# Hybrid block: gated recurrence, top-256 sparse attention, memory attention and feed-forward

A Trainium2 kernel in Tile, and a series of changes to it. Each change is traced through the code, then its result is given.

The kernel runs one block on 1024 tokens of width 1024: a gated linear recurrence over four heads, sparse attention over at most 256 keys per query, attention over 256 memory rows, and a feed-forward part built from seven half-size products. Float32 operands are split into a float32r high part and a remainder, and matmuls on TensorE accumulate the partial products in PSUM banks drawn from four tags of two slots each. ScalarE and VectorE evacuate the banks, GpSimd shares elementwise work in SBUF, and `bisect` finds the threshold of each query in blocks 2 to 7 bit by bit before `sparse_attention` runs its four pipelined stages. Tiles of one tag share slots, so a new tile waits for the accesses of the tile before it in that slot. The ordering between engines comes from tracked reads and writes of the tiles.

## The inputs

The reference program's inputs, by name, type and shape:

~~~text
x: float32 [1, 1024, 1024]
mem: float32 [1, 256, 1024]
w_in: float32 [1, 1024, 3656]
w_out: float32 [1, 1024, 1024]
w_mem_kv: float32 [1, 1024, 512]
lb_logits: float32 [1, 512]
norm_mix: float32 [1, 1024]
norm_mem: float32 [1, 1024]
norm_ffn: float32 [1, 1024]
hg_out_gain: float32 [1, 128]
sa_q_gain: float32 [1, 64]
sa_k_gain: float32 [1, 64]
mem_q_gain: float32 [1, 64]
mem_k_gain: float32 [1, 64]
w_ffn_in: float32 [1, 1024, 5632]
w_ffn_out: float32 [1, 2816, 1024]
~~~

## The kernel

This version passes the check below. Parts that the changes do not touch are left out, as marked.

~~~python
from contextlib import ExitStack
import numpy as np
import concourse.bass as bass
import concourse.tile as tile
from concourse import mybir
from concourse._compat import with_exitstack
F32 = mybir.dt.float32
F32R = mybir.dt.float32r
BF16 = mybir.dt.bfloat16
I32 = mybir.dt.int32
U8 = mybir.dt.uint8
I8 = mybir.dt.int8
AF = mybir.ActivationFunctionType
ALU = mybir.AluOpType
AX = mybir.AxisListType
D = 1024
L = 1024
NMEM = 256
DFF = 2816
EPS = 1e-6
NEG = -1.0e30
TOPK = 256
GROUPS = (1,) * 22
IW_SCALE = 8 ** -0.5 * 64 ** -0.5
OFF_HQ, OFF_HF, OFF_HI, OFF_HG = 0, 512, 1024, 1536
OFF_SQ, OFF_SK, OFF_SV = 2048, 2304, 2560
OFF_IQ, OFF_IK, OFF_IW, OFF_MQ = 2816, 3328, 3392, 3400
C_ID, C_ONE, C_BLK2, C_TRI, C_END = 0, 128, 129, 131, 387
HELD = 832
V_MIX, V_MEM, V_FFN, V_HGO, V_SAQ, V_SAK, V_MQ, V_MK, V_LB, V_END = (
    0, 8, 16, 24, 25, 26, 27, 28, 29, 33)
@with_exitstack
def hybrid_block(ctx, tc, xT, memT, wch, wikw, wv, wkm, wvm, woa, wob, wfi, wfo,
                 vec, cst, lvl, out):
    nc = tc.nc
    V, S, G, T = nc.vector, nc.scalar, nc.gpsimd, nc.tensor
    cp = ctx.enter_context(tc.tile_pool(name="cp", bufs=1))
    hp = ctx.enter_context(tc.tile_pool(name="hp", bufs=1))
    mp = ctx.enter_context(tc.tile_pool(name="mp", bufs=1))
    xp = ctx.enter_context(tc.tile_pool(name="xp", bufs=1))
    wp = ctx.enter_context(tc.tile_pool(name="wp", bufs=4))
    tp = ctx.enter_context(tc.tile_pool(name="tp", bufs=4))
    np_ = ctx.enter_context(tc.tile_pool(name="np", bufs=2))
    pp = ctx.enter_context(tc.tile_pool(name="pp", bufs=2, space=bass.MemoryType.PSUM))
    cnt = [0]
    ph = ["pre"]
    def nm(p):
        cnt[0] += 1
        return f"{ph[0]}_{p}{cnt[0]}"
    def tmp(n=512):
        return tp.tile([128, n], F32, tag="tmp", name=nm("tmp"))
    def bank(tag):
        return pp.tile([128, 512], F32, tag=tag, name=nm(tag))
    def xt(i, shape, dt=F32):
        return xp.tile(shape, dt, tag=f"x{i}", name=nm(f"x{i}_"))
    def mt(i, shape=(128, 1024)):
        return mp.tile(list(shape), F32, tag=f"m{i}", name=nm(f"m{i}_"))
    def ht(p, k, hf):
        return hp.tile([128, 512], F32R, tag=f"h{p}{k}{hf}", name=nm("h"))
    def hs(hf):
        return slice(hf * 512, hf * 512 + 512)
    def bs(b):
        return slice(b * 128, b * 128 + 128)
    packs = cp.tile([128, HELD], F32, name="packs")
    used = [0]
    def held(*shape, dt=F32):
        n = int(np.prod(shape))
        v = packs[:, used[0]:used[0] + n]
        used[0] += n
        if dt != F32:
            v = v.bitcast(dt)
        if len(shape) > 1:
            ax = "abc"[:len(shape)]
            v = v.rearrange(f"p ({' '.join(ax)}) -> p {' '.join(ax)}", **dict(zip(ax, shape)))
        return v
# ... lines 76 to 78 left out
    QUARTERS = [slice(o, o + 32) for o in range(0, 128, 32)]
# ... lines 80 to 85 left out
    lo_engine = [G]
    def split(hi, lo, src, eng=None):
        S.activation(hi, src, AF.Copy)
        (eng or V).tensor_sub(lo, src, hi.bitcast(F32))
    def load_page(src, nk, m, dst=None):
        n = nk * m
        st = wp.tile([128, 1024], F32, tag="wst", name=nm("wst"), bufs=2)
# ... lines 93 to 95 left out
        for c0, c1 in ((0, k0 * m), (k0 * m, n)):
            hi = wp.tile([128, 512], F32R, tag="whi", name=nm("whi"))
            lo = wp.tile([128, 512], F32R, tag="wlo", name=nm("wlo"))
            split(hi[:, :c1 - c0], lo[:, :c1 - c0], st[:, c0:c1], lo_engine[0])
            parts.append((hi, lo))
        def w(p, k):
            t = parts[k // k0][p]
            return t[:, (k % k0) * m:(k % k0) * m + m]
        return w
    PASSES = ((0, 0), (0, 1), (1, 0))
    def narrow_rstd(dst, ss, n, w):
        abx = np_.tile([128, 3, 32], F32, tag="abx", name=nm("abx"))
        a, b, x = (abx[:, i, :w] for i in range(3))
        V.tensor_scalar(x, ss, 1.0 / n, EPS, op0=ALU.mult, op1=ALU.add)
        V.tensor_scalar(b.bitcast(I32), x.bitcast(I32), 1, None, op0=ALU.logical_shift_right)
        V.tensor_scalar(b.bitcast(I32), b.bitcast(I32), -1.0, float(0x5F3759DF),
                        op0=ALU.mult, op1=ALU.add)
        for i in range(4):
            V.scalar_tensor_tensor(a, b, -0.5, x, op0=ALU.mult, op1=ALU.mult)
            V.tensor_mul(a, a, b)
            V.scalar_tensor_tensor(dst if i == 3 else b, a, 1.5, b, op0=ALU.add, op1=ALU.mult)
    def scaled_rstd(ss, n, heads, r, r2):
        w = ss.shape[1]
        rk = np_.tile([128, 8], F32, tag="rk", name=nm("rk"))[:, :w]
        rv = lambda t: t.rearrange("p (a b) -> p a b", b=heads)
        wide = lambda t: t.unsqueeze(2).to_broadcast([128, w // heads, heads])
        V.tensor_mul(rv(rk), rv(ss), wide(r2))
        narrow_rstd(rk, rk, n, w)
        V.tensor_mul(rv(rk), rv(rk), wide(r))
        return rk
    def token_rows(ps, r, heads):
        n = ps.shape[1]
        rows = tmp(n)
        g = n // 128 * heads
        V.tensor_copy(rows.rearrange("p (g c) -> p g c", g=g),
                      r.unsqueeze(2).to_broadcast([128, g, 128 // heads]))
        for j in range(n // 128):
            T.matmul(ps[:, bs(j)], rows[:, bs(j)], ident, start=True, stop=True)
    def gained(hi, lo, src, g):
        S.activation(hi, src, AF.Copy, scale=g)
        V.scalar_tensor_tensor(lo, src, g, hi.bitcast(F32), op0=ALU.mult, op1=ALU.subtract)
    def proj(w, M, h, evac, nk=8, by_k=False):
        order = [(pw, p, k) for pw, p in PASSES for k in range(nk)]
        if by_k:
            order.sort(key=lambda t: t[2])
        for hf in range(2):
            ps = bank("mm")
            for i, (pw, p, k) in enumerate(order):
                T.matmul(ps[:M, :], w(pw, k), h[p][k][hf], start=i == 0,
                         stop=i == len(order) - 1)
            evac(ps, hf)
    def load_full(src, pages):
        st = wp.tile([128, 1024], F32, tag="wst", name=nm("wst"), bufs=2)
        nc.sync.dma_start(st, src)
        t = [xt(i, [128, 1024], F32R) for i in pages]
        split(t[0], t[1], st)
        return lambda p, k: t[p][:, bs(k)]
    def page(i):
        return load_page(wch[i], 8, 128)
# ... lines 155 to 159 left out
    H = [[[None, None] for _ in range(8)] for _ in range(2)]
    rn = held(8)
    rn2 = held(8)
    rrow = cp.tile([128, 1024], F32, name="rrow")
# ... lines 164 to 173 left out
    def squares(src, m, hf, acc):
        if m == 0:
            S.activation(acc, src, AF.Square)
        else:
            sq = tmp()[:, :acc.shape[1]]
            S.activation(sq, src, AF.Square)
            V.tensor_add(acc, acc, sq)
    def rms_rows(acc, hf):
        ss = bank("sm")
        for j in range(4):
            T.matmul(ss[:, j:j + 1], acc[:, bs(j)], one, start=True, stop=True)
        h4 = slice(4 * hf, 4 * hf + 4)
        narrow_rstd(rn[:, h4], ss[:, :4], D, 4)
        r = bank("sm")
        token_rows(r, rn[:, h4], 1)
        S.activation(rrow[:, hs(hf)], r, AF.Copy)
    ph[0] = "idx"
    def stack(st, ps, hf, rs, gain=None):
        o = slice(64 - rs.start, 128 - rs.start)
        if gain is None:
            S.activation(st[rs, hf], ps[rs], AF.Copy)
            V.tensor_sub(st[o, hf], ps[rs], st[rs, hf].bitcast(F32))
        else:
            g = vs[rs, gain:gain + 1]
            S.activation(st[rs, hf], ps[rs], AF.Copy, scale=g)
            V.scalar_tensor_tensor(st[o, hf], ps[rs], g, st[rs, hf].bitcast(F32),
                                   op0=ALU.mult, op1=ALU.subtract)
    ROWS = (slice(0, 64), slice(64, 128))
# ... lines 202 to 219 left out
    def evac_iq(t):
        def evac(ps, hf):
            for j in range(2):
                stack(iqs[t][j], ps, hf, ROWS[j])
        return evac
# ... lines 225 to 295 left out
    for tt in range(2):
        S.activation(vm[:, tt, :], acc[tt][:, :256], AF.Copy, scale=rm[:, tt:tt + 1])
    ph[0] = "idx"
    scp = {b: xt(i, [128, 1024]) for b, i in ((7, 13), (6, 14), (5, 15), (4, 16), (3, 17))}
    sc = {b: scp[b][:, :128 * (b + 1)] for b in scp}
    sc[2] = scp[4][:, 640:]
    waste = {V: scp[5][:, 768:].bitcast(I8), S: scp[3][:, 512:768].bitcast(I8),
             G: scp[3][:, 768:].bitcast(I8)}
    for t2 in range(4):
# ... lines 305 to 307 left out
        for b in range(2, 8):
            for j in range(2):
                h = 2 * t2 + j
                for c0 in range(0, 128 * (b + 1), 512):
                    c1 = min(128 * (b + 1), c0 + 512)
                    lg = bank(("lg", "rc")[j])
                    for p in range(2):
                        T.matmul(lg[:, :c1 - c0], iqs[t2 % 2][j][:, b // 4, bs(b % 4)], ik[p][:, c0:c1],
                                 start=p == 0, stop=p == 1)
                    rl = tmp()
                    S.activation(rl[:, :c1 - c0], lg[:, :c1 - c0], AF.Relu)
                    if h == 0:
                        V.tensor_scalar(sc[b][:, c0:c1], rl[:, :c1 - c0], iww[:, b, 0:1], None,
                                        op0=ALU.mult)
                    else:
                        V.scalar_tensor_tensor(sc[b][:, c0:c1], rl[:, :c1 - c0],
                                               iww[:, b, h:h + 1], sc[b][:, c0:c1],
                                               op0=ALU.mult, op1=ALU.add)
    for b in range(2, 8):
        V.tensor_add(sc[b][:, 128 * b:], sc[b][:, 128 * b:], tri[:, 128:256])
    ph[0] = "mat"
    def sums_q(ssq, ps, hf):
        sq = tmp()
        S.activation(sq, ps, AF.Square)
        pq = bank("sm")
        for j in range(4):
            T.matmul(pq[:, 2 * j:2 * j + 2], sq[:, bs(j)], blk2, start=True, stop=True)
        V.tensor_copy(ssq[:, 4 * hf:4 * hf + 4, :],
                      pq[:, :8].rearrange("p (a b) -> p a b", a=4))
    def q_scale():
        wide = lambda t: t.unsqueeze(2).to_broadcast([128, 8, 2])
        for m in range(2):
            V.tensor_mul(qrs[:, m], qsq[:, m], wide(rn2))
        flat = qrs.rearrange("p a b c -> p (a b c)")
        narrow_rstd(flat, flat, 64, 32)
        for m in range(2):
            V.scalar_tensor_tensor(qrs[:, m], qrs[:, m], 0.125, wide(rn), op0=ALU.mult,
                                   op1=ALU.mult)
    mqs = [xt(8 + h, [128, 2, 512], F32R) for h in range(4)]
    qsq = held(2, 8, 2)
    qrs = held(2, 8, 2)
    for m in range(2):
        def evac_mq(ps, hf, m=m):
            sums_q(qsq[:, m], ps, hf)
            for j in range(2):
                stack(mqs[2 * m + j], ps, hf, ROWS[j], V_MQ)
        proj(page(4 + m), 128, H, evac_mq)
    q_scale()
    M = [None] * 8
    M[6], M[7] = mt(6), mt(7)
    ph[0] = "hg"
    lbw = held(4, 5)
    lbl = vs[:, V_LB:V_LB + 4]
    V.tensor_copy(lbw[:, :, 0], lbl)
# ... lines 362 to 365 left out
    V.tensor_sub(lbw[:, :, 3], lbw[:, :, 2], lbw[:, :, 2])
    V.tensor_scalar(lbw[:, :, 4], lbw[:, :, 3], -1.0, 1.0, op0=ALU.mult, op1=ALU.add)
    Vh = [None] * 4
    heads = {}
    def token_major(g0):
        acc = [bank("lg"), bank("lg"), bank("sm"), bank("sm")]
        for g in range(2):
            w = load_page(wv[g0 + g], 4, 256)
            for tt in range(8):
                o = acc[tt // 2][:, 256 * (tt % 2):256 * (tt % 2) + 256]
                i = 0
                for pw, p in PASSES:
                    for k in range(4):
                        T.matmul(o, H[p][4 * g + k][tt // 4][:, bs(tt % 4)], w(pw, k),
                                 start=g == 0 and i == 0 and tt % 2 == 0,
                                 stop=g == 1 and i == 11 and tt % 2 == 1)
                        i += 1
        return [a.rearrange("p (t d) -> p t d", t=2) for a in acc]
    def scaled_rows(dst, acc):
        for tt in range(8):
            S.activation(dst[tt // 4][:, tt % 4, :], acc[tt // 2][:, tt % 2, :], AF.Copy,
                         scale=rn[:, tt:tt + 1])
    def hgrn_v(pair):
        ph[0] = "hg"
        Vp = [xt(10 + j, [128, 4, 256]) if pair else mt(4 + j, (128, 4, 256)) for j in range(2)]
        scaled_rows(Vp, token_major(2 * pair))
        for j in range(2):
            Vh[2 * pair + j] = lambda c, j=j: Vp[c // 4][:, c % 4, bs(j)]
    def hgrn_proj(h):
        ph[0] = "hg"
        s = 3 * (h % 2)
        Q, K, F = (xt(s + i, [128, 1024]) for i in range(3))
        Gt = M[h] = mt(h)
        heads[h] = (s, Q, K, F, Gt)
        for i, t in enumerate((Q, F, Gt)):
            proj(page(6 + 3 * h + i), 128, H,
                 lambda ps, hf: V.tensor_mul(t[:, hs(hf)], ps, rrow[:, hs(hf)]))
    def hgrn_gates(h):
        ph[0] = "hg"
        s, Q, K, F, Gt = heads[h]
        A = xt(8 + h % 2, [128, 8, 128])
# ... lines 407 to 409 left out
        for hf in range(2):
# ... lines 411 to 414 left out
            S.activation(F[:, sl], F[:, sl], AF.Sigmoid)
            G.tensor_scalar(K[:, sl], K[:, sl], lb1, 1.0, op0=ALU.mult, op1=ALU.mult)
            G.tensor_scalar(F[:, sl], F[:, sl], lb1, lb, op0=ALU.mult, op1=ALU.add)
        for hf in range(2):
            sl = hs(hf)
            S.activation(Af[:, sl], Gt[:, sl], AF.Sigmoid)
            G.tensor_mul(Gt[:, sl], Gt[:, sl], Af[:, sl])
    def hgrn_intra(h):
        s, Q, K, F, Gt, A = heads[h]
        Ad = A[:, :, 0:32]
        def level_products():
            rc = bank("rc")
            for c in range(8):
                for o in QUARTERS:
                    sl = slice(128 * c + o.start, 128 * c + o.stop)
                    T.matmul(rc[o, 32 * c:32 * c + 32], K[:, sl], Q[:, sl], start=True, stop=True)
            return rc[:, :256].rearrange("p (c b) -> p c b", c=8)
        def descend(w, hf):
            n = 256 // w
            v = lambda t: t[:, hs(hf)].rearrange("p (n two w) -> p n two w", two=2, w=w)
            Qv, Kv, Fv = v(Q), v(K), v(F)
            fl, fr = Fv[:, :, 0, 0:1], Fv[:, :, 1, 0:1]
            V.tensor_mul(Qv[:, :, 1, :], Qv[:, :, 1, :], fl.to_broadcast([128, n, w]))
            G.tensor_mul(Kv[:, :, 0, :], Kv[:, :, 0, :], fr.to_broadcast([128, n, w]))
            V.tensor_mul(fl, fl, fr)
        def wide(t):
            return t.unsqueeze(1).to_broadcast([128, 8, 32])
        lg = level_products()
        for hf in range(2):
            V.tensor_mul(Q[:, hs(hf)], Q[:, hs(hf)], F[:, hs(hf)])
        V.tensor_mul(Ad, lg, wide(id32))
        yield
        for i in range(5):
            lg = level_products()
            for hf in range(2):
                descend(1 << i, hf)
            V.copy_predicated(Ad, wide(lv[:, i, :]), lg)
            yield
        for o in QUARTERS[1:]:
            S.activation(A[o, :, o], A[o, :, 0:32], AF.Copy)
            G.memset(A[o, :, 0:o.start], 0.0)
        for w in (32, 64):
# ... lines 457 to 464 left out
            for o in range(0, 128, 2 * w):
                S.activation(A[o:o + w, :, o + w:o + 2 * w],
                             rc[o:o + w, :8 * w].rearrange("p (c w) -> p c w", c=8), AF.Copy)
        tot = np_.tile([128, 8], F32, tag="tot", name=nm("tot"))
        V.tensor_copy(tot, F.rearrange("p (c w) -> p c w", c=8)[:, :, 0])
        heads[h] += (tot,)
    def hgrn_state(h):
        s, Q, K, F, Gt, A, tot = heads[h]
        Kt = xt(s + 2, [128, 2, 512])
        for hf in range(2):
            rc = bank("rc")
            for c in range(4):
                T.transpose(rc[:, bs(c)], K[:, bs(4 * hf + c)], ident)
            S.activation(Kt[:, hf], rc, AF.Copy)
        yield
        St = xt(s + 1, [128, 8, 128])
        for hf in range(2):
# ... lines 482 to 485 left out
            for c in range(4 - hf):
                g = 4 * hf + c
                if g == 0:
                    V.tensor_copy(St[:, 0], kv[:, bs(0)])
                else:
                    V.scalar_tensor_tensor(St[:, g], St[:, g - 1], tot[:, g:g + 1], kv[:, bs(c)],
                                           op0=ALU.mult, op1=ALU.add)
        yield
        On = xt(s + 2, [128, 8, 128])
        so = np_.tile([128, 8], F32, tag="so", name=nm("so"))
        ro = np_.tile([128, 8], F32, tag="ro", name=nm("ro"))
        po = [bank("rc"), bank("rc")]
        for c in range(8):
            o = po[c // 4][:, bs(c % 4)]
            T.matmul(o, A[:, c, :], Vh[h](c), start=True, stop=c == 0)
            if c:
                T.matmul(o, Q[:, bs(c)], St[:, c - 1], start=False, stop=True)
        yield
        for hf in range(2):
            h4 = slice(4 * hf, 4 * hf + 4)
            pv = po[hf].rearrange("p (a b) -> p a b", a=4)
            S.activation(On[:, h4], pv, AF.Square)
            V.tensor_reduce(so[:, h4], On[:, h4], axis=AX.X, op=ALU.add)
        narrow_rstd(ro, so, 128, 8)
        for hf in range(2):
            h4 = slice(4 * hf, 4 * hf + 4)
            V.tensor_mul(On[:, h4], po[hf].rearrange("p (a b) -> p a b", a=4),
                         ro[:, h4].unsqueeze(2).to_broadcast([128, 4, 128]))
        yield
        for hf in range(2):
            rc = bank("rc")
            for c in range(4):
                T.transpose(rc[:, bs(c)], On[:, 4 * hf + c, :], ident)
            V.scalar_tensor_tensor(Gt[:, hs(hf)], rc, vs[:, V_HGO:V_HGO + 1], Gt[:, hs(hf)],
                                   op0=ALU.mult, op1=ALU.mult)
    def run(steps):
        ph[0] = "hg"
        for _ in steps:
            pass
    def bisect(blocks, eng, tag):
        ph[0] = "top"
        on_act = eng is S
        nb = len(blocks)
        w = held(nb, dt=I32)
        xm = held(nb, dt=I32)
        fl = held(nb)
        nf = held(nb)
        ct = held(nb)
        th = held(nb)
        ge = held(nb, dt=I32)
        for j, b in enumerate(blocks):
            V.memset(th[:, j:j + 1], float(2 * TOPK - 128 * (b + 1)) if on_act else float(TOPK))
        def count():
            if on_act:
                V.tensor_scalar(nf.bitcast(I32), fl.bitcast(I32), -2147483648, None,
                                op0=ALU.bitwise_xor)
            for j, b in enumerate(blocks):
                nk = 128 * (b + 1)
                if on_act:
                    S.activation(waste[S][:, :nk], sc[b], AF.Sign, bias=nf[:, j:j + 1],
                                 accum_out=ct[:, j:j + 1])
                else:
                    eng.tensor_scalar(waste[eng][:, :nk], sc[b], fl[:, j:j + 1], None,
                                      op0=ALU.is_ge, op1=ALU.add, accum_out=ct[:, j:j + 1])
            V.tensor_tensor(ge, ct, th, op=ALU.is_ge)
        V.memset(fl, 0.0)
        count()
        V.tensor_scalar(xm, ge, -1.0, None, op0=ALU.add)
        V.memset(w, 0)
        for bit in range(30, -1, -1):
            V.scalar_tensor_tensor(fl.bitcast(I32), w, 1 << bit, xm, op0=ALU.bitwise_or,
                                   op1=ALU.bitwise_xor)
            count()
            V.scalar_tensor_tensor(w, ge, bit, w, op0=ALU.logical_shift_left,
                                   op1=ALU.bitwise_or)
        V.tensor_tensor(fl.bitcast(I32), w, xm, op=ALU.bitwise_xor)
        g = held(nb)
        d = held(nb)
        if on_act:
            for j, b in enumerate(blocks):
                nk = 128 * (b + 1)
                V.tensor_scalar(waste[V][:, :nk], sc[b], fl[:, j:j + 1], None,
                                op0=ALU.is_gt, op1=ALU.add, accum_out=g[:, j:j + 1])
            V.tensor_scalar(g, g, float(TOPK), None, op0=ALU.is_ge)
            V.scalar_tensor_tensor(d, fl, -1.0, fl, op0=ALU.mult, op1=ALU.max)
            V.tensor_scalar(d, d, 5.9604652e-08, 1.1754944e-38, op0=ALU.mult, op1=ALU.max)
            V.tensor_mul(d, d, g)
            V.tensor_add(fl, fl, d)
        for j, b in enumerate(blocks):
            nk = 128 * (b + 1)
            gt, eq = waste[V][:, :nk], waste[G][:, :nk]
            V.tensor_scalar(gt, sc[b], fl[:, j:j + 1], None, op0=ALU.is_gt, op1=ALU.add,
                            accum_out=g[:, j:j + 1])
            G.tensor_scalar(eq, sc[b], fl[:, j:j + 1], None, op0=ALU.is_equal)
            V.tensor_scalar(d[:, j:j + 1], g[:, j:j + 1], -1.0, float(TOPK), op0=ALU.mult,
                            op1=ALU.add)
            V.tensor_tensor_scan(sc[b], eq, eq, 0.0, ALU.add, ALU.bypass)
            V.scalar_tensor_tensor(sc[b], sc[b], d[:, j:j + 1], eq, op0=ALU.is_le, op1=ALU.mult)
            V.scalar_tensor_tensor(sc[b], gt, -1.0, sc[b], op0=ALU.add, op1=ALU.add)
            G.tensor_scalar(sc[b], sc[b], -NEG, 0.0, op0=ALU.mult, op1=ALU.add)
    def memory_attention():
        ph[0] = "mat"
        Pm, PTm = mt(2, (128, 2, 2, 256)), mt(3, (128, 2, 2, 2, 128))
        for b in range(8):
            for m in range(2):
                P, PT = Pm[:, m], PTm[:, m]
                lg = bank("lg").rearrange("p (j k) -> p j k", j=2)
                for j in range(2):
                    for p in range(2):
                        T.matmul(lg[:, j, :], mqs[2 * m + j][:, b // 4, bs(b % 4)],
                                 kms[m][:, j, p, :], start=p == 0, stop=p == 1)
                mx = np_.tile([128, 2], F32, tag="mx", name=nm("mx"))
                sm = np_.tile([128, 2], F32, tag="sm", name=nm("sm"))
                V.tensor_reduce(mx, lg, axis=AX.X, op=ALU.max)
                V.scalar_tensor_tensor(mx, mx, -1.0, qrs[:, m, b, :], op0=ALU.mult, op1=ALU.mult)
                for j in range(2):
                    S.activation(P[:, j, :], lg[:, j, :], AF.Exp, bias=mx[:, j:j + 1],
                                 scale=qrs[:, m, b, j:j + 1], accum_out=sm[:, j:j + 1])
                V.reciprocal(sm, sm)
                for j in range(2):
                    G.tensor_scalar(P[:, j, :], P[:, j, :], sm[:, j:j + 1], 1.0, op0=ALU.mult,
                                    op1=ALU.mult)
                tb = bank("rc").rearrange("p (j k q) -> p j k q", j=2, k=2)
                for j in range(2):
                    for kb in range(2):
                        T.transpose(tb[:, j, kb, :], P[:, j, bs(kb)], ident)
                if m == 0:
                    S.activation(PT, tb, AF.Copy)
                else:
                    V.tensor_copy(PT, tb)
                po = bank("sm")
                for kb in range(2):
                    for j in range(2):
                        h = 2 * m + j
                        T.matmul(po[ROWS[j], 0:128], vm[:, kb, 64 * h:64 * h + 64], PT[:, j, kb, :],
                                 start=kb == 0, stop=kb == 1, skip_group_check=True)
                S.activation(M[6 + m][:, bs(b)], po[:, 0:128], AF.Copy)
    kr = []
    def sparse_keys():
        ph[0] = "sap"
        kr.extend((mt(4), mt(5)))
        for m in range(2):
            def evac_k(ps, hf, m=m):
                o = kr[m][:, hs(hf)]
                S.activation(o, ps, AF.Copy)
                sq = tmp()
                S.activation(sq, ps, AF.Square)
                ss = bank("sm")
                for j in range(4):
                    T.matmul(ss[:, 2 * j:2 * j + 2], sq[:, bs(j)], blk2, start=True, stop=True)
                h4 = slice(4 * hf, 4 * hf + 4)
                rk = scaled_rstd(ss[:, :8], 64, 2, rn[:, h4], rn2[:, h4])
                r = bank("sm")
                token_rows(r, rk, 2)
                V.scalar_tensor_tensor(o, o, vs[:, V_SAK:V_SAK + 1], r, op0=ALU.mult, op1=ALU.mult)
            proj(page(18 + m), 128, H, evac_k)
    sv, sqr = [], []
    def sparse_values():
        ph[0] = "sap"
        sv.extend((xt(6, [128, 4, 256]), xt(7, [128, 4, 256])))
        scaled_rows(sv, token_major(4))
    def sparse_queries():
        ph[0] = "sap"
        sqr.append(xt(12, [128, 1024]))
        def evac_q0(ps, hf):
            sums_q(qsq[:, 0], ps, hf)
            S.activation(sqr[0][:, hs(hf)], ps, AF.Copy)
        proj(page(20), 128, H, evac_q0)
    hgrn_v(0)
# ... lines 655 to 664 left out
    run(hgrn_intra(1))
    hgrn_v(1)
    run(hgrn_state(1))
    hgrn_gates(2)
    run(hgrn_intra(2))
    hgrn_proj(3)
    hgrn_gates(3)
    sparse_keys()
    bisect((7, 4), V, "v")
    run(hgrn_state(2))
    bisect((6, 5, 3, 2), S, "s")
    qst = [[None, None] for _ in range(4)]
    def evac_q1(ps, hf):
        sums_q(qsq[:, 1], ps, hf)
        for j in range(2):
            qst[2 + j][hf] = ht(0, 2 + j, hf)
            stack(qst[2 + j][hf].unsqueeze(1), ps, 0, ROWS[j], V_SAQ)
    ph[0] = "sap"
    proj(page(21), 128, H, evac_q1)
    kst = [[[None, None], [None, None]] for _ in range(4)]
    for hf in range(2):
        for m in range(2):
            for j in range(2):
                h = 2 * m + j
                if m == 0:
                    qst[h][hf] = ht(0, h, hf)
                    stack(qst[h][hf].unsqueeze(1), sqr[0][:, hs(hf)], 0, ROWS[j], V_SAQ)
                for p in range(2):
                    kst[h][p][hf] = ht(1 - p, h + 4 * p, hf)
                src = kr[m][ROWS[j], hs(hf)]
                for o, e in ((ROWS[j], V), (ROWS[1 - j], G)):
                    S.activation(kst[h][0][hf][o], src, AF.Copy)
                    e.tensor_sub(kst[h][1][hf][o], src, kst[h][0][hf][ROWS[j]].bitcast(F32))
    q_scale()
    ph[0] = "sat"
    M[4], M[5] = mt(4), mt(5)
    po_tag = ["mm"]
    def sa_logits(t):
        b, h = t["b"], t["h"]
        nk = 128 * (b + 1)
        m, j = h // 2, h % 2
        i = t["i"]
        mask = sc[b] if b >= 2 else tri[:, 128 * (1 - b):256]
        P = t["P"] = xt((0, 1, 12)[i % 3], [128, 1024])
        mx = t["mx"] = np_.tile([128, 3], F32, tag="mz", name=nm("mz"), bufs=5)
        for c in range(0, (nk + 511) // 512):
            c0, c1 = 512 * c, min(nk, 512 * c + 512)
            lg = bank("lg")
            for p in range(2):
                T.matmul(lg[:, :c1 - c0], qst[h][b // 4][:, bs(b % 4)],
                         kst[h][p][c][:, :c1 - c0], start=p == 0, stop=p == 1)
            V.tensor_tensor_reduce(P[:, c0:c1], lg[:, :c1 - c0], mask[:, c0:c1], 1.0,
                                   -3.0e38, ALU.add, ALU.max, mx[:, c:c + 1])
        rq = t["rq"] = qrs[:, m, b, j:j + 1]
        if nk > 512:
            V.tensor_max(mx[:, 0:1], mx[:, 0:1], mx[:, 1:2])
        V.scalar_tensor_tensor(mx[:, 0:1], mx[:, 0:1], -1.0, rq, op0=ALU.mult, op1=ALU.mult)
    def sa_exp(t):
        P, mx, nk = t["P"], t["mx"], 128 * (t["b"] + 1)
        S.activation(P[:, :nk], P[:, :nk], AF.Exp, bias=mx[:, 0:1], scale=t["rq"],
                     accum_out=mx[:, 2:3])
    def sa_scale(t):
        P, mx, nk = t["P"], t["mx"], 128 * (t["b"] + 1)
        V.reciprocal(mx[:, 2:3], mx[:, 2:3])
        G.tensor_scalar(P[:, :nk], P[:, :nk], mx[:, 2:3], 1.0, op0=ALU.mult, op1=ALU.mult)
    def sa_turn(t):
        P, b, i = t["P"], t["b"], t["i"]
        PT = t["PT"] = xt((2, 8)[i % 2] if b == 7 else (2, 8, 13)[i % 3], [128, 8, 128])
        for g0 in range(0, b + 1, 4):
            g1 = min(b + 1, g0 + 4)
            tb = bank("sm")
            for kb in range(g0, g1):
                T.transpose(tb[:, bs(kb - g0)], P[:, bs(kb)], ident)
            tv = tb[:, :128 * (g1 - g0)].rearrange("p (a b) -> p a b", b=128)
            if g0 == 0:
                S.activation(PT[:, g0:g1, :], tv, AF.Copy)
            else:
                V.tensor_copy(PT[:, g0:g1, :], tv)
    PTs = {}
    def sa_out(t):
        b, h = t["b"], t["h"]
# ... lines 746 to 750 left out
        for kb in range(b + 1):
            for j in range(2):
                T.matmul(po[ROWS[j], 0:128],
                         sv[kb // 4][:, kb % 4, 128 * m + 64 * j:128 * m + 64 * j + 64],
                         PTs[j][:, kb, :], start=kb == 0, stop=kb == b, skip_group_check=True)
        S.activation(M[4 + m][:, bs(b)], po[:, 0:128], AF.Copy)
    def pipeline(items, stages):
        for s in range(len(items) + len(stages) - 1):
            order = list(enumerate(stages))
            for d, stage in order:
                if 0 <= s - d < len(items):
                    stage(items[s - d])
            yield
    def sparse_attention():
        items = [dict(b=b, h=h, i=4 * n + h) for n, b in enumerate(range(7, -1, -1))
                 for h in range(4)]
        return pipeline(items, (sa_logits, lambda t: (sa_exp(t), sa_scale(t)), sa_turn, sa_out))
    lo_engine[0] = V
    MX = [[[None, None] for _ in range(8)] for _ in range(2)]
    x1 = [None] * 8
    def split_mixed(k, place):
        for hf in range(2):
            for p in range(2):
                MX[p][k][hf] = place(p, hf)
            split(MX[0][k][hf], MX[1][k][hf], M[k][:, hs(hf)])
        x1[k] = mt(k)
        nc.sync.dma_start(x1[k], xT[bs(k), :])
    def in_x(i):
        t = [xt(i[hf], [128, 2, 512], F32R) for hf in range(2)]
        return lambda p, hf: t[hf][:, p]
    def evac_add(m, ps, hf):
        V.tensor_add(x1[m][:, hs(hf)], x1[m][:, hs(hf)], ps)
    KA, KB = (0, 1, 2, 6, 7), (3, 4, 5)
    EARLY = (6, 7)
    def fillers():
# ... lines 786 to 795 left out
        ph[0] = "wo"
        for k, i in enumerate(((3, 4), (5, 9), (10, 11))):
            split_mixed(k, in_x(i))
        MA = [[MX[p][k] for k in KA] for p in range(2)]
        for m in EARLY:
            yield
            ph[0] = "wo"
            proj(load_page(woa[m], 5, 128), 128, MA, lambda ps, hf: evac_add(m, ps, hf), nk=5)
    rest = fillers()
    for _ in sparse_attention():
        next(rest, None)
        ph[0] = "sat"
    run(rest)
    ph[0] = "wo"
    MA = [[MX[p][k] for k in KA] for p in range(2)]
    for i, k in enumerate(KB):
        split_mixed(k, lambda p, hf: ht(p, i, hf))
    wb = []
    def load_rows(src, tiles):
        st = wp.tile([128, 1024], F32, tag="wst", name=nm("wst"), bufs=2)
        nc.sync.dma_start(st, src)
        for c in range(2):
            split(tiles[0][c], tiles[1][c], st[:, hs(c)])
        wb.append(lambda p, m: tiles[p][m // 4][:, bs(m % 4)])
    for i in range(3):
        if i == 0:
            t = [xt(14 + p, [128, 2, 512], F32R) for p in range(2)]
            load_rows(wob[i], [[t[p][:, c] for c in range(2)] for p in range(2)])
        else:
            load_rows(wob[i], [[ht(0, 1 + 2 * i + p, c) for c in range(2)] for p in range(2)])
    B11, B21, T2, T1, T3, B22, T4 = range(7)
    NJ = DFF // 128
    NP = NJ // 2
    dp = ctx.enter_context(tc.tile_pool(name="dp", bufs=1, space=bass.MemoryType.DRAM))
    def spare(tag, shape=(128, 512)):
        return dp.tile(list(shape), F32, tag=tag, name=tag)
    xd = [[spare(f"xd{m}{hf}") for hf in range(2)] for m in range(8)]
    gd = [[spare(f"gd{u}_{i}") for i in range(NP)] for u in range(7)]
    def of_x(i):
        t = xt(i, [128, 2, 512], F32R)
        return t[:, 0], t[:, 1]
    PLACE = {B11: (0, 1, 2, 6), B21: (7, 8, ((0, 7, 0), (0, 7, 1)), ((1, 3, 0), (1, 3, 1))),
# ... lines 838 to 842 left out
    def place(u, k):
        i = PLACE[u][k]
        return tuple(ht(*t) for t in i) if isinstance(i, tuple) else of_x(i)
    HB = [[None] * 4 for _ in range(7)]
    def operand(u, k, src, gain=None):
        t = HB[u][k] = place(u, k)
        if gain is None:
            S.activation(t[0], src, AF.Copy)
            return V.tensor_sub(t[1], src, t[0].bitcast(F32)).ins
        else:
            gained(t[0], t[1], src, gain)
    def gains(m):
        return vs[:, V_FFN + m:V_FFN + m + 1]
    def wst():
        return wp.tile([128, 1024], F32, tag="wst", name=nm("wst"), bufs=2)
    def halves(t):
        return t[:, 0:512], t[:, 512:1024]
    raws, sums = {}, {}
    def fetch_tile(j):
        st = ((lambda: xt(12, [128, 1024]), lambda: xt(13, [128, 1024])), (wst, wst),
              (lambda: mt(0), lambda: mt(1)))[j % 3]
        st = [f() for f in st]
        for i in range(2):
            nc.sync.dma_start(st[i], wfi[2 * j + i])
        raws[j] = [halves(t) for t in st]
    def sum_tile(j):
        (a11, a12), (a21, a22) = raws[j]
        (s1, s2), (s3, s4) = (halves(xt((16, 14)[j % 2] + i, [128, 1024])) for i in range(2))
        first = G.tensor_add(s1, a21, a22)
        G.tensor_sub(s2, s1, a11)
        G.tensor_sub(s3, a11, a21)
        G.tensor_sub(s4, a12, s2)
        sums[j] = s1, s2, s3, s4
        return first.ins
# ... lines 877 to 882 left out
    for hf in range(2):
        for m in (0, 4, 1, 5, 2, 6, 3, 7):
# ... lines 885 to 887 left out
            if m not in EARLY:
                w = load_page(woa[m], 5, 128)
                steps = [(w(pw, k), MX[p][KA[k]][hf]) for pw, p in PASSES
                         for k in range(5)] + steps
            for i, (lhs, rhs) in enumerate(steps):
                mm = T.matmul(ps, lhs, rhs, start=i == 0, stop=i == len(steps) - 1)
            if hf and m == 2:
                with tc.issue_after(mm.ins):
                    rms_rows(rrow[:, hs(0)], 0)
# ... lines 897 to 900 left out
            elif m < 4:
                V.tensor_sub(xh(m, 0), xh(m, 1), xh(m, 0))
                S.activation(xh(m, 0), xh(m, 0), AF.Copy, scale=gains(m))
                operand(T1, m, xh(m, 0))
            else:
                operand(B22, m - 4, xh(m, 1), gains(m))
            squares(xh(m, hf), 0 if m == 0 else 1, hf, rrow[:, hs(hf)])
            if hf and m < 4:
                S.activation(xh(m, 1), xh(m, 1), AF.Copy, scale=gains(m))
            if hf and m >= 4:
                k = m - 4
                for u, o, b1, a1 in ((T2, (k, 0), (m, 1), (k, 0)), (T3, (k, 1), (m, 1), (k, 1)),
                                     (T4, (m, 0), (m, 0), (k, 0))):
                    V.scalar_tensor_tensor(xh(*o), xh(*b1), gains(m), xh(*a1), op0=ALU.mult,
                                           op1=ALU.subtract)
                    late.append((u, k, xh(*o)))
# ... lines 917 to 921 left out
    def weights(src):
        t = [wp.tile([128, 512], F32R, tag=g, name=nm(g)) for g in ("whi", "wlo")]
        split(t[0], t[1], src)
        return t
    def product(ps, w, u, first):
        i = 0
        for pw, p in PASSES:
            for k in range(4):
                mm = T.matmul(ps, w[pw][:, bs(k)], HB[u][k][p], start=first and i == 0,
                              stop=i == 11, skip_group_check=True)
                i += 1
        return mm.ins
    def snap(ps):
        t = tmp()
        S.activation(t, ps, AF.Copy)
        return t
    r0, r1 = rrow[:, hs(0)], rrow[:, hs(1)]
    gq = {}
    for j in range(NJ):
        if j:
            fetch_tile(j)
            first = sum_tile(j)
            if j == 1:
                tc.add_manual_dep(first, formed.name, mybir.DependencyInfo(
# ... lines 946 to 994 left out
    PAGES = (0, 1, 2, 6, 7, 8, 4, 9, 11, 3, 5, 10)
    RAW = (16, 17, 12, 13, 14, 15)
    wo_ = {}
    for n, j in enumerate([2 * i for i in range(NP)] + [2 * i + 1 for i in range(NP)]):
        if n < 12:
            wo_[j] = halves(xt(PAGES[n], [128, 1024]))
        else:
            i, hf = divmod(n - 12, 2)
            wo_[j] = tuple(hp.tile([128, 512], F32, tag=f"h{p}{3 + i}{hf}", name=nm("h"))
                           for p in range(2))
    queue = []
    def load(dst, src):
        if queue:
            with tc.issue_after(queue[0]):
                queue[0] = nc.sync.dma_start(dst, src).ins
        else:
            queue.append(nc.sync.dma_start(dst, src).ins)
    def fetch(j, half):
        load(wo_[j][half], wfo[:, 1024 * j + 512 * half:1024 * j + 512 * half + 512])
    s2s = [hp.tile([128, 512], F32, tag=f"h{i % 2}{i // 4}{i // 2 % 2}", name=nm("h"))
# ... lines 1015 to 1031 left out
    def moved(src):
        n = ring[0] % 4
        ring[0] += 1
        if n < 2:
            t = wp.tile([128, 1024], F32R, tag="wst", name=nm("wst"), bufs=2)
        else:
            t = mp.tile([128, 1024], F32R, tag=f"m{4 + n}", name=nm("m"))
        t = halves(t)
        split(t[0], t[1], src)
        return t
    def again(slot, m, hf):
        t = halves(mt(slot))
        for i in range(2):
            load(t[i], xd[m + i][hf])
        return t
# ... lines 1047 to 1073 left out
    def mms(u, banks, w, b, m, i, first):
        for n, (pw, p) in enumerate(PASSES):
            T.matmul(banks[m], w[i][pw][:, bs(m)], b[i][p], start=first and i == 0 and n == 0,
                     stop=i == NP - 1 and n == 2, skip_group_check=True)
    def four(slot, m, hf):
        t = []
        def add(store):
            def begin():
                if not t:
                    t.extend(again(slot, m, hf) + again(slot + 1, m + 2, hf))
                return done
            def done(i, ps):
                V.tensor_add(t[i], t[i], ps)
                if store:
                    nc.sync.dma_start(out[bs(m + i), hs(hf)], t[i])
            return begin
# ... lines 1090 to 1101 left out
    outward(T4, ba, False, four(4, 4, 0)(True))
def _pages(w, c0, width, nk=8):
    p = w[:, c0:c0 + width].reshape(-1, 128, width)
    return np.ascontiguousarray(p.transpose(1, 0, 2).reshape(128, -1))
# ... lines 1106 to 1153 left out
_ARGS = ("xT", "memT", "wch", "wikw", "wv", "wkm", "wvm", "woa", "wob", "wfi", "wfo", "vec",
         "cst", "lvl")
def kernel(**inputs):
    import concourse.bacc as _bacc
    from concourse.bass_utils import run_bass_kernel_spmd as _run
    arrays = _layout(**{k: np.asarray(v) for k, v in inputs.items()})
    nc = _bacc.Bacc("TRN2", target_bir_lowering=False, num_devices=1)
    args = [nc.dram_tensor(k, arrays[k].shape, mybir.dt.from_np(arrays[k].dtype),
                           kind="ExternalInput").ap() for k in _ARGS]
    out = nc.dram_tensor("out", (D, L), F32, kind="ExternalOutput").ap()
    with tile.TileContext(nc, auto_bufs=True, schedule_with_timeline_sim=True) as tc:
        hybrid_block(tc, *args, out)
    r = _run(nc, [arrays], core_ids=[0])
    return np.ascontiguousarray(r.results[0]["out"].T).reshape(1, L, D)
~~~

## The check

Each version is built for the chip and then run in the instruction-level simulator with its race detector on. The run must end, and the outputs must be finite and agree with the reference within bounds. A version can fail by a data race (a PSUM bank conflict among them), a semaphore race, a deadlock, NaN or inf, wrong values, a read of memory that it has not written, or a refusal by the build. The simulator fills memory that was never written with NaN and refuses most reads of bytes that still belong to an earlier tile. Tile gives a tile its slot at its first write; tiles of one tag take their slots in the order in which the code first writes them, while other ready work may be reordered; a deadlock over slots is found when the kernel is built.

## Change 1, to the kernel above

~~~diff
--- before.py
+++ after.py
@@ -591,9 +591,9 @@
                 P, PT = Pm[:, m], PTm[:, m]
                 lg = bank("lg").rearrange("p (j k) -> p j k", j=2)
                 for j in range(2):
-                    for p in range(2):
-                        T.matmul(lg[:, j, :], mqs[2 * m + j][:, b // 4, bs(b % 4)],
-                                 kms[m][:, j, p, :], start=p == 0, stop=p == 1)
+                    for p, rs in ((0, slice(0, 128)), (1, ROWS[j])):
+                        T.matmul(lg[:, j, :], mqs[2 * m + j][rs, b // 4, bs(b % 4)],
+                                 kms[m][rs, j, p, :], start=p == 0, stop=p == 1)
                 mx = np_.tile([128, 2], F32, tag="mx", name=nm("mx"))
                 sm = np_.tile([128, 2], F32, tag="sm", name=nm("sm"))
                 V.tensor_reduce(mx, lg, axis=AX.X, op=ALU.max)
~~~

In `memory_attention`, the second logits matmul now contracts only the 64 rows `ROWS[j]` of `mqs` and `kms` instead of all 128. Two things are to be checked: whether `ROWS[j]` of `mqs[2 * m + j]` and of `kms[m][:, j, 1, :]` hold the query's high part and the key's low part, and whether the 64-row matmul accumulates onto everything the first matmul wrote in `lg[:, j, :]`.

`evac_mq` calls `stack(mqs[2 * m + j], ps, hf, ROWS[j], V_MQ)`, which writes the rounded query at `ROWS[j]` and the remainder at the other 64 rows, so `ROWS[j]` is the high part. The writes of `kms` are not printed, but the removed line read all 128 rows at both `p`, so the narrower read takes only written bytes. The `p = 1` matmul keeps 128 stationary columns and 256 output columns, exactly what `p = 0` wrote.

What decides is the bank. One `bank("lg")` holds both heads, `j = 0` in columns 0 to 255 and `j = 1` in columns 256 to 511. PE issues contractions over rows 0–127, 0–63, 0–127 and 64–127. The second and fourth are different row tiles of the 64-row mode, and both write all four quadrants of this bank. The Trainium skill ("PSUM — Partial Sum Buffer") says different row tiles cannot access one bank at the same time and leaves the synchronization to software. The reader, `V.tensor_reduce(mx, lg, axis=AX.X, op=ALU.max)`, follows both, and the matmul between them brings no semaphore wait. The two writes are unordered.

Verdict: it fails with a data race.

Result: the version failed with a data race.

~~~text
PsumBankConflict: PSUM bank conflict (core 0): PE WRITE(mat_lg384_1867) and the earlier PE WRITE(mat_lg384_1867) both use PSUM bank 5, partitions 0-31, and nothing orders them: the earlier instruction is PE instruction #836 and engine PE is only synchronized with PE instructions through #656. PSUM collision: two Tensor Engine matmuls from different row tiles (stationary operands at SBUF partitions 0 and 64, tiling mode 64x128) write the same PSUM bank quadrant (partitions 0-127 and 0-127) without ordering. The PE array runs different row tiles of one tiling mode concurrently; on trn2 this is NRT error 1004 (PSUM_COLLISION) at 4 or more fp32 columns per matmul and silently wrong sums at 1-2 columns. Order the two with a semaphore wait, or put them on different banks. (neuron-cc's scheduler fences such pairs, in a pass concourse does not run; Tile serializes the accesses to each PSUM bank.)
[cut]
~~~

## Change 2, to the kernel above

~~~diff
--- before.py
+++ after.py
@@ -526,39 +526,46 @@
         ph[0] = "top"
         on_act = eng is S
         nb = len(blocks)
-        w = held(nb, dt=I32)
         xm = held(nb, dt=I32)
         fl = held(nb)
-        nf = held(nb)
         ct = held(nb)
-        th = held(nb)
-        ge = held(nb, dt=I32)
-        for j, b in enumerate(blocks):
-            V.memset(th[:, j:j + 1], float(2 * TOPK - 128 * (b + 1)) if on_act else float(TOPK))
-        def count():
-            if on_act:
-                V.tensor_scalar(nf.bitcast(I32), fl.bitcast(I32), -2147483648, None,
-                                op0=ALU.bitwise_xor)
+        lt = held(nb, dt=I32)
+        fb = fl.bitcast(I32)
+        sign = -2147483648 if on_act else 0
+        if on_act:
+            nx = held(nb, dt=I32)
+            th = held(nb)
+            for j, b in enumerate(blocks):
+                V.memset(th[:, j:j + 1], float(2 * TOPK - 128 * (b + 1)))
+        def count(bit=0):
             for j, b in enumerate(blocks):
                 nk = 128 * (b + 1)
                 if on_act:
-                    S.activation(waste[S][:, :nk], sc[b], AF.Sign, bias=nf[:, j:j + 1],
+                    S.activation(waste[S][:, :nk], sc[b], AF.Sign, bias=fl[:, j:j + 1],
                                  accum_out=ct[:, j:j + 1])
                 else:
                     eng.tensor_scalar(waste[eng][:, :nk], sc[b], fl[:, j:j + 1], None,
                                       op0=ALU.is_ge, op1=ALU.add, accum_out=ct[:, j:j + 1])
-            V.tensor_tensor(ge, ct, th, op=ALU.is_ge)
+            if on_act:
+                V.tensor_tensor(lt, ct, th, op=ALU.is_lt)
+            else:
+                V.tensor_scalar(lt, ct, float(TOPK), float(1 << bit), op0=ALU.is_lt, op1=ALU.mult)
         V.memset(fl, 0.0)
         count()
-        V.tensor_scalar(xm, ge, -1.0, None, op0=ALU.add)
-        V.memset(w, 0)
+        V.tensor_scalar(xm, lt, -1.0, None, op0=ALU.mult)
+        V.tensor_scalar(fb, xm, (1 << 30) | sign, None, op0=ALU.bitwise_xor)
         for bit in range(30, -1, -1):
-            V.scalar_tensor_tensor(fl.bitcast(I32), w, 1 << bit, xm, op0=ALU.bitwise_or,
-                                   op1=ALU.bitwise_xor)
-            count()
-            V.scalar_tensor_tensor(w, ge, bit, w, op0=ALU.logical_shift_left,
-                                   op1=ALU.bitwise_or)
-        V.tensor_tensor(fl.bitcast(I32), w, xm, op=ALU.bitwise_xor)
+            if bit and on_act:
+                V.tensor_scalar(nx, fb, 1 << (bit - 1), None, op0=ALU.bitwise_xor)
+            count(bit)
+            if on_act:
+                V.scalar_tensor_tensor(fb, lt, bit, nx if bit else fb,
+                                       op0=ALU.logical_shift_left, op1=ALU.bitwise_xor)
+            else:
+                V.scalar_tensor_tensor(fb, fb, (1 << bit) >> 1, lt, op0=ALU.bitwise_xor,
+                                       op1=ALU.bitwise_xor)
+        if on_act:
+            V.tensor_scalar(fb, fb, sign, None, op0=ALU.bitwise_xor)
         g = held(nb)
         d = held(nb)
         if on_act:
~~~

In `bisect`, the change drops `w`, `ge` and `nf`, and updates the trial threshold in place by XOR with `lt`, in negated form on the ScalarE path. Two things are to be checked: whether each XOR update of `fb` clears a rejected bit and sets the next for both values of `xm`, and whether `fl` carries the sign that `count` and the later comparisons expect on each path.

`xm` is `lt` times -1.0, so 0 or all ones, and the V path starts with `fb` equal to `xm ^ (1 << 30)`. Per trip `lt` is 0 or `1 << bit`, a power of two that fp32 holds exactly, and the Trainium skill ("DVE: scalar operands, raw-bit mode, write accounting and state across instructions") calls raw-bit XOR and shifts exact. With `xm` 0, 0x40000000 becomes 0x20000000 when rejected and 0x60000000 when accepted. With `xm` -1, 0xBFFFFFFF becomes 0xDFFFFFFF or 0x9FFFFFFF, the complements. At bit 0, `(1 << bit) >> 1` is 0. The 31 trips therefore end on the removed `w ^ xm`.

On S, `nx` flips the next bit and `lt` shifted by `bit` flips the rejected one. `sign` flips bit 31, so `bias=fl` is minus the threshold, as `AF.Sign` needs. The closing XOR restores the sign before `is_gt` and `is_equal` read `fl`; on V `sign` is 0. Each write of `fb` follows `lt`, which reads every `ct` column that S produced from `fl`. `held` takes 6 or 8 columns per block against 9.

Verdict: it passes the check.

Result: the version passed the check.

## Change 3, on top of change 2

~~~diff
--- before.py
+++ after.py
@@ -699,9 +699,10 @@
                 for p in range(2):
                     kst[h][p][hf] = ht(1 - p, h + 4 * p, hf)
                 src = kr[m][ROWS[j], hs(hf)]
-                for o, e in ((ROWS[j], V), (ROWS[1 - j], G)):
-                    S.activation(kst[h][0][hf][o], src, AF.Copy)
-                    e.tensor_sub(kst[h][1][hf][o], src, kst[h][0][hf][ROWS[j]].bitcast(F32))
+                o = ROWS[j]
+                for r in (o, ROWS[1 - j]):
+                    S.activation(kst[h][0][hf][r], src, AF.Copy)
+                V.tensor_sub(kst[h][1][hf][o], src, kst[h][0][hf][o].bitcast(F32))
     q_scale()
     ph[0] = "sat"
     M[4], M[5] = mt(4), mt(5)
@@ -717,9 +718,9 @@
         for c in range(0, (nk + 511) // 512):
             c0, c1 = 512 * c, min(nk, 512 * c + 512)
             lg = bank("lg")
-            for p in range(2):
-                T.matmul(lg[:, :c1 - c0], qst[h][b // 4][:, bs(b % 4)],
-                         kst[h][p][c][:, :c1 - c0], start=p == 0, stop=p == 1)
+            for p, rs in ((0, slice(0, 128)), (1, ROWS[j])):
+                T.matmul(lg[:, :c1 - c0], qst[h][b // 4][rs, bs(b % 4)],
+                         kst[h][p][c][rs, :c1 - c0], start=p == 0, stop=p == 1)
             V.tensor_tensor_reduce(P[:, c0:c1], lg[:, :c1 - c0], mask[:, c0:c1], 1.0,
                                    -3.0e38, ALU.add, ALU.max, mx[:, c:c + 1])
         rq = t["rq"] = qrs[:, m, b, j:j + 1]
~~~

The low half of the sparse keys is now written only in rows `ROWS[j]` of `kst[h][1]`, and the second matmul of `sa_logits` contracts only those rows. Two things are to be checked: whether every read of `kst[h][1]` stays within the rows still written, and whether the same rows of `qst[h]` hold the query's high part for each `h`.

`kst[h][1][hf]` is now written by `V.tensor_sub(kst[h][1][hf][o], src, kst[h][0][hf][o].bitcast(F32))`, with `o = ROWS[j]` and `h = 2 * m + j`, over 512 columns. `sa_logits` takes `j` as `h % 2` and at `p = 1` reads `kst[h][p][c][rs, :c1 - c0]` with `rs = ROWS[j]`, at most 512 columns. At `p = 0` it reads 128 rows of `kst[h][0]`, which the loop `for r in (o, ROWS[1 - j])` fills. Each read stays inside written rows.

For heads 0 and 1 the loop, and for heads 2 and 3 `evac_q1`, call `stack` with `ROWS[j]`, which puts the high part there and the remainder in the other 64 rows. So `p = 0` gives high and low query times high key, and `p = 1` gives high query times low key. The term left out, remainder times remainder, is also absent from `PASSES`.

Each `bank("lg")` of `sa_logits` receives one 128-row matmul and one 64-row matmul. A later head enters that slot only after `V.tensor_tensor_reduce` has read it, so different row tiles of the 64-row mode never meet there.

Verdict: it passes the check.

Result: the version passed the check.

## Change 4, to the kernel above

~~~diff
--- before.py
+++ after.py
@@ -710,9 +710,9 @@
         for c in range(0, (nk + 511) // 512):
             c0, c1 = 512 * c, min(nk, 512 * c + 512)
             lg = bank("lg")
-            for p in range(2):
-                T.matmul(lg[:, :c1 - c0], qst[h][b // 4][:, bs(b % 4)],
-                         kst[h][p][c][:, :c1 - c0], start=p == 0, stop=p == 1)
+            for p, rs in ((0, slice(0, 128)), (1, ROWS[j])):
+                T.matmul(lg[:, :c1 - c0], qst[h][b // 4][rs, bs(b % 4)],
+                         kst[h][p][c][rs, :c1 - c0], start=p == 0, stop=p == 1)
             V.tensor_tensor_reduce(P[:, c0:c1], lg[:, :c1 - c0], mask[:, c0:c1], 1.0,
                                    -3.0e38, ALU.add, ALU.max, mx[:, c:c + 1])
         rq = t["rq"] = qrs[:, m, b, j:j + 1]
~~~

In `sa_logits`, the second matmul now contracts only rows `ROWS[j]` of `qst` and `kst`, while the writes of both buffers stay as they were. Two things are to be checked: whether `ROWS[j]` pairs the query's high part with the low part of the same head's key, and whether the 64-row matmul adds to every element of `lg` that the 128-row matmul started.

`stack` writes `st[rs, hf]` as the rounded query and `st[o, hf]` as the remainder, with `o` the opposite 64 rows, and every `qst` call passes `ROWS[j]`. For head `h = 2 * m + j`, `src` is `kr[m][ROWS[j], hs(hf)]`; `kst[h][0]` receives its rounded copy and `kst[h][1]` the remainder, each in both row halves. `sa_logits` recovers the same `j` from `h % 2`. At `p = 1`, `ROWS[j]` therefore multiplies the high query by the low key of the same head. Only remainder times remainder is lost, a product that `PASSES` leaves out of every projection too.

`rs` limits the contraction rows. The stationary slice `bs(b % 4)` still has 128 columns and the moving slice `c1 - c0`, so both matmuls write 128 partitions by `c1 - c0` columns. By the Trainium skill ("PSUM — Partial Sum Buffer"), the `p = 0` matmul clears and sets the bits there, and one without the start flag adds where they are set.

Here a bank holds one head's chunk, hence one 64-row tile, and its slot is reused only after `V.tensor_tensor_reduce` has read it.

Verdict: it passes the check.

Result: the version passed the check.

## Change 5, on top of change 2

~~~diff
--- before.py
+++ after.py
@@ -717,9 +717,9 @@
         for c in range(0, (nk + 511) // 512):
             c0, c1 = 512 * c, min(nk, 512 * c + 512)
             lg = bank("lg")
-            for p in range(2):
-                T.matmul(lg[:, :c1 - c0], qst[h][b // 4][:, bs(b % 4)],
-                         kst[h][p][c][:, :c1 - c0], start=p == 0, stop=p == 1)
+            for p, rs in ((0, slice(0, 128)), (1, ROWS[j])):
+                T.matmul(lg[:, :c1 - c0], qst[h][b // 4][rs, bs(b % 4)],
+                         kst[h][p][c][rs, :c1 - c0], start=p == 0, stop=p == 1)
             V.tensor_tensor_reduce(P[:, c0:c1], lg[:, :c1 - c0], mask[:, c0:c1], 1.0,
                                    -3.0e38, ALU.add, ALU.max, mx[:, c:c + 1])
         rq = t["rq"] = qrs[:, m, b, j:j + 1]
~~~

With the `bisect` rewrite in place, the second matmul of `sa_logits` is narrowed from 128 contraction rows to `ROWS[j]` of `qst` and `kst`. Two things are to be checked: whether the products of the rows left out of `kst[h][1]` are small enough to omit from the logits within the bounds, and whether the full and the 64-row matmul form one accumulation group in `lg`.

In `ROWS[1 - j]`, `qst[h]` holds the query's remainder, from the second write of `stack`, and `kst[h][1]` a second copy of the key's remainder. The rows left out contribute remainder times remainder. If rounding leaves a remainder of at most 2^-n of its value, each such product is at most 2^-2n of the full one. The projections that produce these queries and keys omit the same order, since `PASSES = ((0, 0), (0, 1), (1, 0))` has no `(1, 1)`. The choice of keys lies in `mask`, which is `sc[b]` as `bisect` finished it or a part of `tri`, and neither is computed from `qst` or `kst`, so the term only perturbs the exponent's argument smoothly.

At `p = 0` the matmul runs with `start` true over 128 rows; at `p = 1` it runs with `stop` true over 64. Both address `lg[:, :c1 - c0]` with 128 stationary columns, so the second adds onto each element of the first. The chunk's bank receives these two matmuls and is then read by `V.tensor_tensor_reduce`, which the next tile in that slot waits for. One group is open per bank, with a single 64-row tile.

Verdict: it passes the check.

Result: the version passed the check.
